# A change to a kernel

A Trainium2 kernel in raw Bass. Each change is traced through the code before it is run; then its result is given, and at the end why.

## The inputs

From the reference program:

~~~python
D_MODEL = 1024
BATCH = 1
SEQ = 2048
DEPTH = 1
DEC_BATCH = 8
DEC_SEQ = 16
PAST_LEN = 1024
CHUNK = 64
Q_BLOCK = 128
FOX_DIM = 64
FOX_HEADS = (D_MODEL // 2) // FOX_DIM
FOX_WIDTH = FOX_HEADS * FOX_DIM
GDN_DK = 128
GDN_DV = 128
GDN_HEADS = (D_MODEL // 2) // GDN_DV
GDN_QK = GDN_HEADS * GDN_DK
GDN_WIDTH = GDN_HEADS * GDN_DV
GDN_CONV_CH = 2 * GDN_QK + GDN_WIDTH
GDN_CONV = 4
MIX_WIDTH = FOX_WIDTH + GDN_WIDTH
D_FF = ((8 * D_MODEL // 3 + 127) // 128) * 128
FFN_CONV = 3
N_IN = 3 * FOX_WIDTH + FOX_HEADS + GDN_CONV_CH + 2 * GDN_HEADS + GDN_WIDTH
EPS = 1e-6
kernel_name = 'hybrid_fox_gdn_convffn_stream_step'
~~~

The reference program's inputs, by name, type and shape:

~~~text
x_prompt: float32 [1, 2048, 1024]
x_sample: float32 [8, 16, 1024]
cache_fox_k: float32 [1, 8, 1024, 8, 64]
cache_fox_v: float32 [1, 8, 1024, 8, 64]
cache_fox_logf: float32 [1, 8, 1024, 8]
state_gdn: float32 [1, 8, 4, 128, 128]
state_gdn_conv: float32 [1, 8, 3, 1536]
state_ffn_conv: float32 [1, 8, 2, 5632]
w_in: float32 [1, 1024, 3600]
b_fox_f: float32 [1, 8]
gdn_conv_w: float32 [1, 4, 1536]
gdn_a_log: float32 [1, 4]
gdn_dt_bias: float32 [1, 4]
gdn_norm_w: float32 [1, 128]
w_o: float32 [1, 1024, 1024]
norm_mix_w: float32 [1, 1024]
norm_ffn_w: float32 [1, 1024]
w_up: float32 [1, 1024, 5632]
ffn_conv_w: float32 [1, 3, 5632]
ffn_conv_b: float32 [1, 5632]
w_down: float32 [1, 2816, 1024]
norm_final_w: float32 [1024]
~~~

## The kernel

This version passes the check below. Parts that the changes do not touch are left out, as marked.

~~~python
from contextlib import ExitStack
import concourse.bass as bass
from concourse import mybir
P = 128
NEG = -1e30
EPS = 1e-6
F32 = mybir.dt.float32
F32R = mybir.dt.float32r
ALU = mybir.AluOpType
ACT = mybir.ActivationFunctionType
AX = mybir.AxisListType
BANK = 512
# ... lines 13 to 15 left out
    def sb(self, name, shape, dt=F32):
        return self.stack.enter_context(self.nc.sbuf_tensor(f"{self.name}_{name}", shape, dt))
# ... lines 18 to 32 left out
def spread(ap, shape):
    return ap.to_broadcast(list(shape))
def make_constants(nc, c, pool, step, later, upto):
    DB, DS = c["DB"], c["DS"]
    def keep(t, pattern, base, mult, fill=0.0, op=ALU.is_ge):
        step(nc.gpsimd.affine_select(out=t, in_=t, pattern=pattern, base=base, channel_multiplier=mult,
                                     compare_op=op, fill=fill))
# ... lines 40 to 75 left out
def project(nc, c, io, bank):
    ph = Phase(nc, "proj")
    D, FW, FH, GC, GH, GW, CW = (c[k] for k in ("D", "FW", "FH", "GC", "GH", "GW", "CW"))
    DB, DS, SEQ, NT = c["DB"], c["DS"], c["SEQ"], c["NT"]
# ... lines 80 to 87 left out
    HB = KD // 2
# ... lines 89 to 105 left out
        whole, ph.stack = ph.stack, lent
        raw_h, raw_l = (ph.sb(n, [P, KD, TOK]) for n in ("raw_h", "raw_l"))
        ph.stack = whole
# ... lines 109 to 163 left out
        name, at, skip = outs[p]
# ... lines 165 to 177 left out
    with nc.Block() as block:
# ... lines 179 to 300 left out
        def _(act):
# ... lines 302 to 307 left out
            def first_hi(h):
                act.wait_ge(w0_scaled, h + 1)
                nc.scalar.copy(wh[:, 0, k_half(h), 0:halves], w[:, k_half(h), 0:halves]).then_inc(w0_hi, 1)
# ... lines 311 to 315 left out
            def split_hi(p):
# ... lines 317 to 322 left out
                nc.scalar.copy(wh[:, p % 2, :, 0:n], w[:, :, 0:n]).then_inc(w_hi, 1)
            def row_out(p, t):
# ... lines 325 to 328 left out
                if p in gate_cols:
                    at, many, to = gate_cols[p]
                    nc.scalar.copy(gy[:, t, to:to + many], bank[:, 2 + r % 2, at:at + many]).then_inc(gates_read, 1)
# ... lines 332 to 348 left out
            def gates():
                act.wait_ge(gate_v, 4)
                nc.scalar.activation(gy[:], gy[:], ACT.Exp, scale=-1.0).then_inc(gate_a, 1)
# ... lines 352 to 354 left out
                nc.scalar.activation(gout[:, :, GH:], gln[:, :, FH + GH:], ACT.Exp, scale=-1.0).then_inc(gate_a, 1)
# ... lines 356 to 362 left out
                act.dma_start(io["gb_tok"][SEQ:, :], gout[:, NT - 1]).then_inc(gates_stored, 16)
# ... lines 364 to 396 left out
        def _(dve):
# ... lines 398 to 408 left out
            def keep_lo(t):
                for h in range(2):
                    dve.wait_ge(xh_ready, 2 * t + (h + 1))
                    at = slice(h * HB, (h + 1) * HB), slice(t * P, (t + 1) * P)
                    nc.vector.tensor_tensor(xl[:, at[0], at[1]], bank[:, h, :].rearrange("p (k t) -> p k t", t=P),
                                            xh[:, at[0], at[1]], ALU.subtract).then_inc(xl_ready, 1)
# ... lines 415 to 427 left out
            def gates():
                sh = [P, NT, NS]
                dve.wait_ge(gates_read, 2 * NT)
                nc.vector.tensor_tensor(gy[:], gy[:], spread(sign[:].unsqueeze(1), sh), ALU.mult).then_inc(gate_v, 1)
                dve.wait_ge(gate_v, 1)
                nc.vector.tensor_tensor(gy[:], gy[:], spread(shift[:].unsqueeze(1), sh), ALU.add).then_inc(gate_v, 1)
# ... lines 434 to 510 left out
        def _(pool):
# ... lines 512 to 535 left out
            pool.sem_inc(ident_ready, 1)
# ... lines 537 to 546 left out
            pool.sem_inc(consts_ready, 1)
# ... lines 548 to 555 left out
        at = next(programs[n], None)
# ... lines 557 to 563 left out
class Delta:
    PERIOD = 72.0
    def __init__(self, ph, nc, c, io, bank, banks, r):
        self.nc, self.c, self.io, self.bank, self.r = nc, c, io, bank, r
        GH, GC, DV, DB, SEQ = (c[k] for k in ("GH", "GC", "DV", "DB", "SEQ"))
# ... lines 569 to 586 left out
        self.LT, self.AT, self.X, self.XT, self.x0 = (wide(n) for n in ("LT", "AT", "X", "XT", "x0"))
        self.S, self.oc, self.mixed = (wide(n) for n in ("S", "oc", "mixed"))
        self.wn, self.nwT, self.dl = self.kb, self.qn, self.kn
        self.dec, self.osq, self.on = self.dx, self.dx, self.x0
# ... lines 591 to 619 left out
    def sync(self, sp):
        s, io, GH, NC = self.s, self.io, self.GH, self.NC
        DV, FW, DB = (self.c[k] for k in ("DV", "FW", "DB"))
# ... lines 623 to 665 left out
    def tensor(self, pe):
        s, c, GH = self.s, self.c, self.GH
        DB, DS = c["DB"], c["DS"]
        ident = c["ident"][:]
# ... lines 670 to 677 left out
        def decay(t):
            tri, mask = (c["tri_s"], self.r.mask_s) if self.streams(t) else (c["tri"], self.r.mask)
# ... lines 680 to 753 left out
        for t in range(self.NC + 1):
# ... lines 755 to 797 left out
            for n in range(1, self.levels(t)):
# ... lines 799 to 801 left out
                pairs(t, 1, self.LT, self.X, "w_mm")
                if n >= 2:
# ... lines 804 to 806 left out
                    for h in range(GH):
                        mm = pe.transpose(self.at(t, 0, h), self.X[:, h, :], ident)
# ... lines 809 to 824 left out
    def scalar(self, act):
        s, c, nc, GH, DV = self.s, self.c, self.nc, self.GH, self.c["DV"]
        for t in range(self.NC + 1):
# ... lines 828 to 845 left out
            for n, (dst, r, due) in enumerate(((self.knT, 2, 10.4), (self.kbT, 0, 11.4), (self.qnT, 2, 14.0),
# ... lines 847 to 849 left out
                nc.scalar.copy(dst[:], self.heads(t, r)).then_inc(s["unitT_out"], 1)
            yield at + 18.6
            act.wait_ge(s["x0_mm"], t + 1)
            nc.scalar.copy(self.X[:], self.heads(t, 1)).then_inc(s["x_ready"], 1)
            for n in range(2, self.levels(t)):
                yield self.level_at(t, n) + 2.6
                act.wait_ge(s["xt_mm"], (self.LEVELS - 2) * t + n - 1)
                nc.scalar.copy(self.XT[:], self.heads(t, 0)).then_inc(s["xt_ready"], 1)
# ... lines 858 to 861 left out
            if self.streams(t):
                yield end + 6.5
                act.wait_ge(s["dlT_mm"], 1)
                nc.scalar.copy(self.dlT[:], self.heads(t, 1)).then_inc(s["dlT_ready"], 1)
                yield end + 15.0
                act.wait_ge(s["oT_mm"], 1)
                nc.scalar.copy(self.oT[:], self.heads(t, 2)).then_inc(s["oT_ready"], 1)
# ... lines 869 to 871 left out
            nc.scalar.copy(self.oc[:], self.heads(t, 1 if self.streams(t) else 2)).then_inc(s["o_out"], 1)
            act.wait_ge(s["o_out"], t + 1)
            nc.scalar.activation(self.osq[:], self.oc[:], ACT.Square).then_inc(s["o_sq"], 1)
    def gpsimd(self, pool):
# ... lines 876 to 880 left out
        def weigh_z(t):
            pool.wait_ge(s["z_loaded"], 16 * t + 16)
            after(pool, s["mix_ready"], t)
            nc.gpsimd.tensor_tensor(self.zn[:], self.z[:], spread(self.gnorm[:].unsqueeze(1), [P, GH, DV]), ALU.mult) \
# ... lines 885 to 903 left out
        for t in range(self.NC + 1):
# ... lines 905 to 913 left out
            nc.gpsimd.tensor_tensor(self.x0[:], self.LT[:], spread(c["level0_t"][:].unsqueeze(1), [P, GH, P]), ALU.mult) \
                .then_inc(s["pool_x0"], 1)
            pool.wait_ge(s["pool_x0"], t + 1)
            nc.gpsimd.tensor_tensor(self.XT[:], self.x0[:], spread(c["ident"][:].unsqueeze(1), [P, GH, P]), ALU.add) \
# ... lines 918 to 922 left out
    def vector(self, dve):
        s, c, nc, GH, DB = self.s, self.c, self.nc, self.GH, self.c["DB"]
        tt, V = nc.vector.tensor_tensor, ALU.mult
# ... lines 926 to 928 left out
        for t in range(self.NC + 1):
# ... lines 930 to 934 left out
            tt(gs[:, 2 * GH:], gs[:, GH:2 * GH], gs[:, 0:GH], ALU.subtract).then_inc(s["gsum_v"], 1)
            yield at + 3.6
            dve.wait_ge(s["decay_mm"], t + 1)
            tt(self.dx[:], self.heads(t, 2), self.per_head(gs[:, 0:GH]), ALU.subtract).then_inc(s["decay_v"], 1)
            yield at + 4.0
            dve.wait_ge(s["squares_ready"], 2 * t + 2)
            nc.vector.tensor_reduce(self.ss[:], self.sq[:], AX.X, ALU.add).then_inc(s["sumsq_ready"], 1)
            yield at + 6.0
            dve.wait_ge(s["tok_turned"], 3 * t + 3)
            tt(self.vb[:], self.heads(t, 2), self.per_head(gb[:, GH:]), V).then_inc(s["scaled_ready"], 1)
# ... lines 945 to 949 left out
            tt(self.f_kb[:], unit[:, GH:], gb[:, GH:], V).then_inc(s["fac_v"], 1)
            tt(self.f_bG[:], gb[:, GH:], ex[:, 0:GH], V).then_inc(s["fac_v"], 1)
            dve.wait_ge(s["fac_v"], 4 * t + 1)
            tt(self.f_qG[:], self.f_q[:], ex[:, 0:GH], V).then_inc(s["fac_v"], 1)
            yield at + 8.4
            tt(self.kn[:], self.heads(t, 0), self.per_head(unit[:, GH:]), V).then_inc(s["scaled_ready"], 1)
            yield at + 9.2
            dve.wait_ge(s["fac_v"], 4 * t + 4)
            tt(self.kb[:], self.heads(t, 0), self.per_head(self.f_kb[:]), V).then_inc(s["scaled_ready"], 1)
            yield at + 10.0
            tt(self.qn[:], self.heads(t, 1), self.per_head(self.f_q[:]), V).then_inc(s["scaled_ready"], 1)
            yield at + 10.8
            tt(self.qG[:], self.heads(t, 1), self.per_head(self.f_qG[:]), V).then_inc(s["scaled_ready"], 1)
# ... lines 963 to 965 left out
            tt(self.LT[:], self.heads(t, 1), self.dec[:], V).then_inc(s["lt_ready"], 1)
            yield at + 17.0
            dve.wait_ge(s["kk_mm"], 2 * t + 2)
            tt(self.AT[:], self.heads(t, 2), self.dec[:], V).then_inc(s["lt_ready"], 1)
            for n in range(1, self.levels(t)):
# ... lines 971 to 973 left out
                tt(self.wn[:], self.heads(t, 1), spread(c["level"][n][:].unsqueeze(1), [P, GH, P]), V) \
# ... lines 975 to 977 left out
                if n < self.levels(t) - 1:
                    tt(self.X[:], self.heads(t, 2), self.X[:], ALU.add).then_inc(s["x_ready"], 1)
                else:
                    tt(self.XT[:], self.heads(t, 2), self.XT[:], ALU.add).then_inc(s["xt_last"], 1)
# ... lines 982 to 992 left out
            else:
# ... lines 994 to 1000 left out
                nc.vector.tensor_reduce(self.so[:], self.osq[:], AX.X, ALU.add).then_inc(s["o_sum"], 1)
        t = self.NC
        end = self.last_at(t)
        for b in range(DB):
# ... lines 1005 to 1013 left out
            if b == 1:
                dve.wait_ge(s["o_sq"], t + 1)
                nc.vector.tensor_reduce(self.so[:], self.osq[:], AX.X, ALU.add).then_inc(s["o_sum"], 1)
class Prompt:
    SPEED = 0.62
    LEAD = 8.0
    KC, KM = 66, 98
    def __init__(self, ph, nc, c, io, bank, banks, r, streams):
        self.nc, self.c, self.io, self.bank, self.r, self.streams = nc, c, io, bank, r, streams
        self.rows, self.keys, self.out = banks[0:2], banks[2:4], banks[4]
        FH, FD, SEQ = (c[k] for k in ("FH", "FD", "SEQ"))
        NB = SEQ // P
        self.FH, self.FD, self.NB, self.NG = FH, FD, NB, NB // 4
        self.groups = FH * self.NG
        assert 2 * FD == P and NB * FH == P and 4 * P == BANK
        self.ktok, self.qtok = ph.sb("p_ktok", [P, NB, P]), ph.sb("p_qtok", [P, NB, P])
        self.v = ph.sb("p_v", [P, 2, NB, FD + 1])
        self.k_hi, self.k_lo, self.q_both, self.q_hi = (ph.sb("p_" + n, [rows, 2, SEQ], F32R) for n, rows in (
            ("k_hi", P), ("k_lo", self.KM), ("q_both", P), ("q_hi", self.KM)))
        self.f, self.before = (ph.sb("p_" + n, [P, NB, FH]) for n in ("f", "before"))
        self.cneg, self.c_left = ph.sb("p_cneg", [P, FH, NB]), ph.sb("p_c_left", [P, FH, NB])
# ... lines 1035 to 1046 stand in the diff
    def width(self, G, b):
        return BANK - P * max(0, b - 4 * (G % self.NG))
    def blocks(self, G):
        return 4 * (G % self.NG + 1)
    def row_width(self, G, i, j):
        return (i + 1) * P if j == G % self.NG else BANK
    def set_times(self):
        def cost(G):
            first = sum(self.row_width(G + 1, i, j) for i in range(4) for j in range((G + 1) % self.NG + 1)) \
                if G + 1 < self.groups else 0
            return 2.65e-3 * sum(self.width(G, b) for b in range(self.blocks(G))) + 0.95e-3 * first + 1.6 + \
                (0.5 * 4 if G % self.NG in (1, 2) else 0.0)
        self.group_at, at = [], 34.0
        for G in range(self.groups):
# ... lines 1061 to 1065 left out
        for G in range(self.groups):
# ... lines 1067 to 1073 left out
        for G in range(self.groups):
            h, g = divmod(G, self.NG)
# ... lines 1076 to 1083 left out
                                 (("k", "q")[g - 1], h + 1, n)))
        self.uses = sorted(uses)
        self.use = {tag: n for n, (_, tag) in enumerate(self.uses)}
    def row_bank(self, r):
        return self.bank[:, self.rows[r % 2], :]
    def sync(self, sp):
        s, io, FD, NB, SEQ = self.s, self.io, self.FD, self.NB, self.c["SEQ"]
# ... lines 1091 to 1097 stand in the diff
            cols = slice(h * FD, (h + 1) * FD)
            for e in range(2):
                sp.dma_start(self.qtok[:, :, e * FD:(e + 1) * FD], io["q_tok"][0:SEQ, cols].rearrange(in_head, p=P)) \
                    .then_inc(s["q_loaded"], 16)
        def load_v(h):
            sp.dma_start(self.v[:, h % 2, :, 0:FD], io["v_p"][:, h * FD:(h + 1) * FD].rearrange(in_head, p=P)) \
                .then_inc(s[f"v_loaded{h % 2}"], 16)
        def load_c(h):
            sp.dma_start(self.k_lo[FD:FD + 2, h % 2].bitcast(F32), io["c_rows"][:, h, :]) \
# ... lines 1107 to 1119 stand in the diff
            h, g = divmod(G, self.NG)
            yield self.group_at[G] + 3.0
            if g == 0 and h + 1 < self.FH:
                sp.wait_ge(s["row_mm"], self.use["q", h, 3] + 1)
                load_k(h + 1)
                load_q(h + 1)
                if h >= 1:
                    sp.wait_ge(s["pv_mm"], self.first_key[G])
                load_v(h + 1)
# ... lines 1129 to 1131 left out
                yield self.group_at[G] + 12.0
                self.store(sp, G - 1)
        yield self.end + 14.0
        self.store(sp, self.groups - 1)
        for a in range(2):
            sp.wait_ge(s[f"o_stored{a}"], 16 * (self.groups // 2))
    def first_scalar(self, act):
# ... lines 1139 to 1157 stand in the diff
        sp.dma_start(self.io["mix_tok"][g * BANK:(g + 1) * BANK, h * self.FD:(h + 1) * self.FD]
                     .rearrange("(n p) d -> p n d", p=P), self.o[:, G % 2]).then_inc(self.s[f"o_stored{G % 2}"], 16)
    def rows_tensor(self, pe):
        s, c, NB, FD = self.s, self.c, self.NB, self.FD
        ident = c["ident"][:]
        def sums(r):
            out = self.row_bank(r)[:, 0:P]
            pe.wait_ge(s["f_loaded"], 16)
            pe.wait_ge(s["f_step"], NB)
# ... lines 1167 to 1169 left out
        def turn_sums(r):
            pe.wait_ge(s["c_ready"], 2)
            pe.transpose(self.row_bank(r)[:, 0:P], self.c_top[:].bitcast(F32).rearrange("p h n -> p (h n)"), ident)
            pe.transpose(self.row_bank(r)[:, P:2 * P], self.c_left[:].rearrange("p h n -> p (h n)"), ident) \
                .then_inc(s["row_mm"], 1)
        def turn_in(r, kind, h, n):
            if n == 0:
                pe.wait_ge(s["k_loaded" if kind == "k" else "q_loaded"], 32 * h + 32)
            src = self.ktok if kind == "k" else self.qtok
            for b in range(4):
                mm = pe.transpose(self.row_bank(r)[:, b * P:(b + 1) * P], src[:, 4 * n + b, :], ident)
            mm.then_inc(s["row_mm"], 1)
        def logits(r, G, i, j):
            h, g = divmod(G, self.NG)
            a, wide = h % 2, self.row_width(G, i, j)
# ... lines 1185 to 1191 stand in the diff
            pe.matmul(out, self.q_both[:, a, cols], self.k_hi[:, a, keys], start=True, stop=False)
            mm = pe.matmul(out, self.q_hi[0:self.KC, a, cols], self.k_lo[0:self.KC, a, keys], start=False, stop=j < g)
            if j == g:
                mm = pe.matmul(out[:, wide - P:], self.r.ident[:], self.r.causal[:], start=False, stop=True)
            mm.then_inc(s["row_mm"], 1)
# ... lines 1197 to 1203 stand in the diff
            pe.wait_ge(s["oT_ready"], G + 1)
            for i in range(4):
                mm = pe.transpose(self.row_bank(r)[:, i * (FD + 1):(i + 1) * (FD + 1)], self.oT[:, i * P:(i + 1) * P],
                                  c["ident"][0:FD + 1, 0:FD + 1])
            mm.then_inc(s["row_mm"], 1)
        for r, (at, tag) in enumerate(self.uses):
            yield at
            after(pe, s["row_free"], r - 1)
# ... lines 1212 to 1221 left out
    def keys_tensor(self, pe):
        s = self.s
        for (G, b), at in self.key_at.items():
            h, g = divmod(G, self.NG)
# ... lines 1226 to 1231 left out
            if b == 0:
                pe.wait_ge(s["row_free"], self.use["m", G] + 1)
            after(pe, s["p_ready"], u - 1)
            pe.matmul(out, self.k_hi[:, a, keys], self.q_both[:, a, cols], start=True, stop=False)
            mm = pe.matmul(out, self.k_lo[:, a, keys], self.q_hi[:, a, cols], start=False, stop=b < 4 * g)
            if b >= 4 * g:
                mm = pe.matmul(out[:, 0:P], self.r.causal[:], self.r.ident[:], start=False, stop=True)
            mm.then_inc(s["key_mm"], 1)
    def values_tensor(self, pe):
        s = self.s
        for (G, b), at in self.key_at.items():
            h, g = divmod(G, self.NG)
# ... lines 1244 to 1251 left out
    def rows_scalar(self, act):
        s, nc, FD = self.s, self.nc, self.FD
        for r, (at, tag) in enumerate(self.uses):
            bank = self.row_bank(r)
            if tag[0] in ("k", "q"):
# ... lines 1257 to 1259 left out
                act.wait_ge(s["row_mm"], r + 1)
                if n == 0 and h >= 2:
                    act.wait_ge(s["key_mm"], self.first_key[(h - 1) * self.NG])
                if kind == "k":
                    nc.scalar.copy(self.k_hi[:, h % 2, cols], bank).then_inc(s["hi_ready"], 1)
                else:
                    nc.scalar.mul(self.q_both[:, h % 2, cols], bank, float(FD) ** -0.5)
# ... lines 1267 to 1281 stand in the diff
                nc.scalar.copy(self.c_top[:], self.cneg[:]).then_inc(s["c_ready"], 1)
    def keys_scalar(self, act):
        s, nc = self.s, self.nc
        for (G, b), at in self.key_at.items():
            u, wide = self.first_key[G] + b, self.width(G, b)
            yield at + 1.6
            act.wait_ge(s["key_mm"], u + 1)
            after(act, s["pv_mm"], u - 2)
            nc.scalar.activation(self.pT[:, u % 3, BANK - wide:BANK], self.bank[:, self.keys[u % 2], BANK - wide:BANK],
                                 ACT.Exp).then_inc(s["p_ready"], 1)
    def out_scalar(self, act):
        s, nc = self.s, self.nc
        for G in range(self.groups):
            yield self.key_at[G, self.blocks(G) - 1] + 5.0
            act.wait_ge(s["pv_mm"], self.first_key[G] + self.blocks(G))
            if G >= 1:
                act.wait_ge(s["row_mm"], self.use["o", G - 1] + 1)
            nc.scalar.copy(self.oT[:], self.bank[0:self.FD + 1, self.out, :]).then_inc(s["oT_ready"], 1)
    def vector(self, dve):
        s, nc, NB, FD = self.s, self.nc, self.NB, self.FD
        tt = nc.vector.tensor_tensor
        def keep_lo(r, kind, h, n):
            a, cols = h % 2, slice(n * BANK, (n + 1) * BANK)
            dve.wait_ge(s["hi_ready"], 8 * h + (4 if kind == "q" else 0) + n + 1)
            if kind == "k":
                tt(self.k_lo[0:FD, a, cols], self.row_bank(r)[0:FD], self.k_hi[0:FD, a, cols], ALU.subtract) \
                    .then_inc(s["row_free"], 1)
            else:
                rows = self.q_both[FD:P, a, cols]
                nc.vector.scalar_tensor_tensor(rows, self.row_bank(r)[FD:P], float(FD) ** -0.5, rows.bitcast(F32),
                                               ALU.mult, ALU.subtract).then_inc(s["row_free"], 1)
        def row_max(r, G, i, j):
            g = G % self.NG
            dve.wait_ge(s["row_mm"], r + 1)
            if i == 0 and j == 0 and G >= 2:
                dve.wait_ge(s["row_mm"], self.use["m", G - 2] + 1)
            nc.vector.tensor_reduce(self.low[:, G % 2, i, j:j + 1], self.row_bank(r)[:, 0:self.row_width(G, i, j)],
# ... lines 1319 to 1331 stand in the diff
            dve.wait_ge(s["row_mm"], r + 1)
            nc.vector.reciprocal(self.inv[:, a, :], turned[:, :, FD]).then_inc(s["inv_ready"], 1)
            dve.wait_ge(s["inv_ready"], G + 1)
            if G >= 2:
                dve.wait_ge(s[f"o_stored{a}"], 16 * (G // 2))
# ... lines 1337 to 1343 stand in the diff
            dve.wait_ge(s["f_step"], n)
            tt(self.before[:, n, :], self.before[:, n - 1, :], self.f[:, n - 1, :], ALU.add).then_inc(s["f_step"], 1)
        for r, (at, tag) in enumerate(self.uses):
            if tag == ("c", 0):
                yield at + 2.0
                dve.wait_ge(s["row_mm"], r + 1)
                nc.vector.tensor_scalar(self.cneg[:], self.row_bank(r)[:, 0:P].rearrange("p (n h) -> p h n", h=self.FH),
                                        -1.0, None, ALU.mult).then_inc(s["row_free"], 1)
                yield at + 4.0
                dve.wait_ge(s["c_ready"], 1)
                tt(self.c_left[:], self.cneg[:], self.c_top[:].bitcast(F32), ALU.subtract).then_inc(s["c_ready"], 1)
            elif tag == ("c", 1):
                yield at + 2.0
                dve.wait_ge(s["row_mm"], r + 1)
                nc.vector.tensor_copy(self.c_rows[:], self.row_bank(r)[:, 0:2 * P].rearrange("p (e t) -> p e t", t=P)) \
                    .then_inc(s["row_free"], 1)
# ... lines 1360 to 1371 left out
class Sample:
    PERIOD = 33.0
    def __init__(self, ph, nc, c, io, bank, banks):
        self.nc, self.c, self.io, self.bank = nc, c, io, bank
        self.turned, self.logit, self.last = banks[0:2], banks[2:4], banks[4]
        FH, FD, FW, DB, DS, PAST = (c[k] for k in ("FH", "FD", "FW", "DB", "DS", "PAST"))
# ... lines 1378 to 1384 left out
        self.s = {n: ph.sem("s_" + n) for n in (
            "new_loaded new_turned new_ready k_loaded0 k_loaded1 f_loaded v_loaded0 v_loaded1 q_ready f_step suffix_mm "
            "suffix_ready rows_mm rows_out kt_mm kt_out_v kt_out_a s_mm s_out max_ready p_ready inv_ready pt_mm pt_out_v pt_out_a "
            "pv_mm o_out o_ready o_stored").split()}
    def place(self, sb, prompt, lent):
        c, NP, NK = self.c, self.NP, self.NK
        FH, FD, FW, DB, DS, PAST = (c[k] for k in ("FH", "FD", "FW", "DB", "DS", "PAST"))
# ... lines 1392 to 1395 left out
        self.q_tok, self.k_tok, self.f_new = sb("q_tok", [P, FW]), sb("k_tok", [P, FW]), sb("f_new", [P, 32 + FH])
# ... lines 1397 to 1399 left out
        self.logits, self.low = sb("logits", [P, PAST + DS]), sb("low", [P, 3])
        self.neg_max, self.row_sum, self.inv_sum = sb("nmax", [P, 1]), sb("rsum", [P, 1]), sb("inv", [P, 2])
        self.pT, self.pT_new = sb("pT", [P, NK, P]), sb("pT_new", [DS, P])
        self.all_heads = self.q_tok[:].rearrange("p (h d) -> p h d", d=FD)
# ... lines 1404 to 1412 left out
    def gpsimd_first(self, pool):
        cf = self.io["cache_fox_logf"].rearrange("l b (n p) h -> p (l b n) h", p=P)
        pool.dma_start(self.f.rearrange("p b n h -> p (b n) h"), cf).then_inc(self.s["f_loaded"], 16)
    def sync(self, sp):
        s, io, DB, DS, SEQ, FD = self.s, self.io, self.c["DB"], self.c["DS"], self.c["SEQ"], self.c["FD"]
        ck = io["cache_fox_k"].rearrange("l b (n p) h d -> (l b) p n (h d)", p=P)
        cv = io["cache_fox_v"].rearrange("l b (n p) h d -> (l b) p n (h d)", p=P)
        def load_k(b):
            if b >= 2:
                sp.wait_ge(s["kt_mm"], self.NK * (b - 1))
            sp.dma_start(self.k[b % 2][:], ck[b]).then_inc(s[f"k_loaded{b % 2}"], 16)
        def load_v(b):
            if b >= 2:
                sp.wait_ge(s["pv_mm"], b - 1)
            sp.dma_start(self.v[:, b % 2], cv[b]).then_inc(s[f"v_loaded{b % 2}"], 16)
            sp.dma_start(self.v_new[:, b % 2], io["v_s"][b * DS:(b + 1) * DS, :]).then_inc(s[f"v_loaded{b % 2}"], 16)
        def store(b):
            sp.wait_ge(s["o_ready"], b + 1)
            rows = slice(SEQ + b * DS, SEQ + (b + 1) * DS)
# ... lines 1432 to 1436 left out
        sp.wait_ge(self.prompt.s["row_free"], len(self.prompt.uses))
        for dst, src in ((self.q_tok[:], io["q_tok"][SEQ:, :]), (self.k_tok[:], io["k_s"]),
# ... lines 1439 to 1441 left out
        load_v(0)
        load_v(1)
        for b in range(DB):
            if b + 2 < DB:
# ... lines 1446 to 1448 left out
                load_v(b + 2)
# ... lines 1450 to 1455 left out
    def tensor(self, pe):
        s, c, NP, NK, DB, DS = self.s, self.c, self.NP, self.NK, self.c["DB"], self.c["DS"]
        ident = c["ident"][:]
        def suffix_sums():
            pe.wait_ge(s["f_loaded"], 16)
            pe.wait_ge(s["f_step"], NK + 2)
# ... lines 1462 to 1466 left out
        def turn_k(b, n):
            if n == 0:
                pe.wait_ge(s[f"k_loaded{b % 2}"], 16 * (b // 2) + 16)
# ... lines 1470 to 1517 left out
        for n in range(NK):
            yield self.begin + 0.4 + 0.7 * n
            if n == 0:
                pe.wait_ge(self.prompt.s["row_free"], len(self.prompt.uses))
# ... lines 1522 to 1524 left out
        for n, src in enumerate((self.q_tok, self.k_tok)):
# ... lines 1526 to 1557 left out
    def turned_out(self, copy, b, n, sem):
        copy(self.kT[:, :, n * P:(n + 1) * P], self.turned_bank(n).rearrange("p (c t) -> p c t", t=P)) \
# ... lines 1560 to 1564 left out
    def scalar(self, act):
# ... lines 1566 to 1568 left out
        nc.scalar.copy(self.sums[:], self.bank[:, self.logit[0]:self.logit[0] + 2, :].rearrange("p a n -> p (a n)")) \
            .then_inc(s["suffix_ready"], 1)
        def k_out(b, n):
            act.wait_ge(s["kt_mm"], NK * b + n + 1)
            after(act, s["s_mm"], 3 * b)
            self.turned_out(nc.scalar.copy, b, n, "kt_out_a")
# ... lines 1575 to 1577 left out
        for b in range(DB):
            yield self.at(b) + 14.0
            act.wait_ge(s["max_ready"], b + 1)
            nc.scalar.activation(self.logits[:], self.logits[:], ACT.Exp, scale=-1.0, bias=self.neg_max[:],
# ... lines 1582 to 1589 left out
            nc.scalar.copy(self.pT[:, 4:, :], self.bank[:, self.logit[1], :].rearrange("p (b k) -> p b k", k=P)) \
# ... lines 1591 to 1595 left out
    def vector(self, dve):
        s, c, nc, NP, NK, DB, DS, FH, FD = (self.s, self.c, self.nc, self.NP, self.NK, self.c["DB"], self.c["DS"],
                                            self.c["FH"], self.c["FD"])
        tt, cp = nc.vector.tensor_tensor, nc.vector.tensor_copy
        PAST, ident = NK * P, c["ident"]
        def parts(b):
# ... lines 1602 to 1607 left out
            nc.vector.tensor_scalar(self.pick[:, a, :].rearrange("p (h q) -> p h q", q=DS),
                                    spread(self.head_of[:].unsqueeze(2), [P, FH, DS]), self.stream_of[:, b:b + 1], None,
                                    ALU.mult).then_inc(s["q_ready"], 1)
        def logits_out(b, n):
# ... lines 1612 to 1615 left out
            nc.vector.tensor_scalar(self.logits[:, at:at + w], self.bank[:, bk, 0:w], -1.0, None, ALU.mult, ALU.min,
                                    accum_out=self.low[:, n:n + 1]).then_inc(s["s_out"], 1)
# ... lines 1618 to 1621 left out
        def out(b):
            dve.wait_ge(s["pv_mm"], b + 1)
            nc.vector.scalar_tensor_tensor(self.all_heads, self.bank[:, self.last, :].rearrange("p (h d) -> p h d", d=FD),
                                           self.inv_sum[:, b % 2:b % 2 + 1],
                                           spread(c["stream_rows"][:].unsqueeze(2), [P, FH, FD]), ALU.mult, ALU.mult) \
                .then_inc(s["o_out"], 1)
            dve.wait_ge(s["o_out"], b + 1)
            nc.vector.tensor_reduce(self.o[:, b, :], self.all_heads.rearrange("p h d -> p d h"), AX.X, ALU.add) \
                .then_inc(s["o_ready"], 1)
        yield 3.0
        nc.vector.tensor_reduce(self.head_of[:], ident[:].rearrange("p (m h) -> p h m", h=FH), AX.X, ALU.add) \
            .then_inc(s["new_ready"], 1)
        nc.vector.tensor_reduce(self.stream_of[:], ident[:].rearrange("p (e b h) -> p b e h", e=2, b=DB), AX.XY, ALU.add) \
            .then_inc(s["new_ready"], 1)
        nc.vector.memset(self.f_after[:, NK - 1, :], 0.0).then_inc(s["f_step"], 1)
        dve.wait_ge(s["f_loaded"], 16)
        for e in range(2):
            rows = self.f_twice.rearrange("p n (e b h) -> p e b n h", e=2, b=DB)
            cp(rows[:, e], self.f).then_inc(s["f_step"], 1)
        for n in range(NK - 2, -1, -1):
            dve.wait_ge(s["f_step"], NK + 1 - n)
            tt(self.f_after[:, n, :], self.f_after[:, n + 1, :], self.f_twice[:, n + 1, :], ALU.add) \
                .then_inc(s["f_step"], 1)
        yield 17.0
        dve.wait_ge(s["suffix_ready"], 1)
        low = self.sums[DB * FH:]
        tt(low, self.bank[DB * FH:, self.logit[0]:self.logit[0] + 2, :].rearrange("p a n -> p (a n)"),
           low.bitcast(F32), ALU.subtract).then_inc(s["suffix_ready"], 1)
        yield self.begin + 0.3
        dve.wait_ge(self.prompt.s["row_free"], len(self.prompt.uses))
# ... lines 1652 to 1655 left out
        cp(self.new_l[0:DS].rearrange("q (h r) -> q h r", r=DS),
           spread(ident[0:DS, 0:DS].unsqueeze(1), [DS, FH, DS])).then_inc(s["new_ready"], 1)
# ... lines 1658 to 1669 left out
        cp(self.new_l[32:].rearrange("k (h r) -> k h r", r=DS),
           spread(ident[32:32 + FH, 32:32 + FH].unsqueeze(2), [FH, FH, DS])).then_inc(s["new_ready"], 1)
# ... lines 1672 to 1675 left out
        cp(self.new_r[0:DS].rearrange("k (b r) -> k b r", r=DS),
           spread(c["causal_s"][0:DS, :].unsqueeze(1), [DS, DB, DS])).then_inc(s["new_ready"], 1)
        for b in range(DB):
# ... lines 1679 to 1683 left out
            nc.vector.tensor_reduce(self.neg_max[:], self.low[:], AX.X, ALU.min).then_inc(s["max_ready"], 1)
# ... lines 1685 to 1704 left out
                .then_inc(s["pt_out_v"], 1)
            for n in (4, 6):
                if b + 1 < DB:
                    yield self.kt_due(b + 1, n)
                    k_out(b + 1, n)
        yield self.at(DB) + 15.0
        dve.wait_ge(s["inv_ready"], DB)
# ... lines 1712 to 1720 stand in the diff
    r = Rounded(ph, c)
    d = Delta(ph, nc, c, io, bank, (0, 1, 2), r)
    t = Sample(ph, nc, c, io, bank, (3, 4, 5, 6, 7))
    with ExitStack() as first:
        whole, ph.stack = ph.stack, first
        p = Prompt(ph, nc, c, io, bank, (3, 4, 5, 6, 7), r, t)
        ph.stack = whole
    t.place(lambda n, *shape: ph.sb("s_" + n, *shape), p, d.S_s)
    with nc.Block() as block:
# ... lines 1730 to 1745 left out
        def _(dve):
            nc.vector.tensor_copy(r.ident[:], c["ident"][:]).then_inc(r.ready, 1)
            nc.vector.tensor_copy(r.causal[:], c["causal"][:]).then_inc(r.ready, 1)
            nc.vector.tensor_copy(r.mask[:], c["decay_mask"][:]).then_inc(r.ready, 1)
            nc.vector.tensor_copy(r.mask_s[:], c["decay_mask_s"][:]).then_inc(r.ready, 1)
            nc.vector.tensor_scalar(r.minus[:], c["ident"][:], -1.0, None, ALU.mult).then_inc(r.ready, 1)
            weave(d.vector(dve), p.vector(dve), t.vector(dve))
    ph.close()
def mix(nc, c, io, bank):
    ph = Phase(nc, "mix")
    D, SEQ, NT = c["D"], c["SEQ"], c["NT"]
    M = c["FW"] + c["GW"]
    KD, KM, HB = D // P, M // P, BANK // P
    ND = D // BANK
    assert KM == 2 * HB and KD == 2 * HB and ND == 2
    w = ph.sb("w", [P, KM, D])
# ... lines 1762 to 1765 left out
    mT, hT = ph.sb("mT", [P, KM, P]), ph.sb("hT", [P, KD, P])
# ... lines 1767 to 1774 left out
    with nc.Block() as block:
# ... lines 1776 to 1795 left out
        def _(pe):
# ... lines 1797 to 1804 left out
            def products(t):
# ... lines 1806 to 1808 left out
                for n in range(ND):
                    for k in range(KM):
                        mm = pe.matmul(bank[:, 2 + n, :], mT[:, k, :], w[:, k, n * BANK:(n + 1) * BANK],
                                       start=(k == 0), stop=(k == KM - 1))
# ... lines 1813 to 1836 left out
        def _(act):
            def norm_factor(t):
# ... lines 1839 to 1842 left out
                nc.scalar.activation(ln_ms[:], ss[:], ACT.Ln, scale=1.0 / D, bias=c["eps"][:]).then_inc(ln_done, 1)
                act.wait_ge(ln_done, t + 1)
                nc.scalar.activation(rs[:], ln_ms[:], ACT.Exp, scale=-0.5).then_inc(rs_ready, 1)
            def copy_in(t):
                act.wait_ge(in_mm, 2 * t + 1)
                nc.scalar.copy(mT[:, 0:HB, :], bank[:, 0, :].rearrange("p (k t) -> p k t", t=P)).then_inc(in_out_a, 1)
            def split_hi(t):
                act.wait_ge(hT_ready, 2 * t + 4)
                nc.scalar.copy(hn_hi[:, :, rows(t)], hT[:]).then_inc(hi_ready, 1)
            act.sem_inc(in_out_a, 1)
# ... lines 1853 to 1864 left out
        def _(dve):
# ... lines 1866 to 1880 left out
            def weigh_out(t):
                for n in range(2):
# ... lines 1883 to 1885 left out
                    nc.vector.tensor_tensor(hT[:, n * HB:(n + 1) * HB, :],
                                            bank[:, 4 + n, :].rearrange("p (k t) -> p k t", t=P),
                                            spread(norm_w[:, n * HB:(n + 1) * HB].unsqueeze(2), [P, HB, P]), ALU.mult) \
                        .then_inc(hT_ready, 1)
            def split_lo(t):
                dve.wait_ge(hi_ready, t + 1)
                nc.vector.tensor_tensor(hn_lo[:, :, rows(t)], hT[:], hn_hi[:, :, rows(t)], ALU.subtract) \
                    .then_inc(split_done, 1)
            dve.sem_inc(in_out_v, 1)
            dve.sem_inc(h_ready, 2)
            dve.sem_inc(hT_ready, 2)
            dve.sem_inc(h_stored, 16)
            dve.sem_inc(split_done, 1)
# ... lines 1899 to 1918 left out
def ffn_up(nc, c, io, bank):
    ph = Phase(nc, "up")
    D, F2, FC, DB, DS, SEQ = (c[k] for k in ("D", "F2", "FC", "DB", "DS", "SEQ"))
# ... lines 1922 to 1924 left out
    TOK, CK = SEQ + P, 436
    chunks = [(n * CK, CK, False) for n in range(4)] + [(4 * CK, TOK - 4 * CK, True)]
    TP = SEQ - 4 * CK
# ... lines 1928 to 1944 left out
        at = (4 * q + n) * P
# ... lines 1946 to 1974 left out
    with nc.Block() as block:
# ... lines 1976 to 2004 left out
        def _(pe):
            pe.sem_inc(s["up_mm"], UNITS)
# ... lines 2007 to 2037 left out
        def _(act):
            act.sem_inc(s["raw_ready"], BANKS_CREDIT)
            for a in range(2):
                act.sem_inc(s[f"g_stored{a}"], 16)
            act.wait_ge(s["setup_ready"], 2 + (NF2 * RS + BANK - 1) // BANK)
            def split_hi(i, a):
# ... lines 2044 to 2046 left out
                nc.scalar.copy(w_parts[:, a, 0], w[:]).then_inc(s["w_hi_ready"], 1)
            def body(i, a, last):
                for n, (col, width, _), unit, slot, stores in each_chunk(i, a):
# ... lines 2050 to 2052 left out
                    for e in range(2):
# ... lines 2054 to 2056 left out
                        for streams, r, _, cols, _ in parts(slot, e, n):
                            if streams:
                                ins = nc.scalar.copy(r[:, :, H2:], src[:, cols].rearrange("p (b r) -> p b r", b=DB))
# ... lines 2060 to 2063 left out
                        nc.scalar.activation(acc[:, slot, e, 0:width], src, ACT.Identity,
                                             scale=vecs[:, 2, at], bias=vecs[:, 3, at]).then_inc(s["raw_ready"], 1)
# ... lines 2066 to 2077 left out
        def _(dve):
# ... lines 2079 to 2085 left out
            dve.sem_inc(s["conv_done"], 4)
# ... lines 2087 to 2140 left out
def ffn_down(nc, c, io, bank):
    ph = Phase(nc, "down")
    D, F2, SEQ = c["D"], c["F2"], c["SEQ"]
    NF, NT, ND = F2 // 2 // P, c["NT"], D // BANK
# ... lines 2145 to 2158 left out
    def step(b, f):
        return b * NF + f
# ... lines 2161 to 2181 left out
    with nc.Block() as block:
# ... lines 2183 to 2241 left out
        def _(act):
            def split(b, f, a):
                if b == 0:
                    act.wait_ge(s[f"w{a}_loaded"], 8 * (f - a) + 16)
                    nc.scalar.copy(w_hi[:, bass.ds(f, 1), :], y[:, 2 + a:3 + a]).then_inc(s["w_hi_ready"], 1)
                act.wait_ge(s[f"g{a}_loaded"], 8 * step(b, f - a) + 16)
                before_step(act, b, f)
                nc.scalar.copy(g_hi[:, a, 0:width(b)], g_raw[:, a, 0:width(b)]).then_inc(s["g_hi_ready"], 1)
# ... lines 2250 to 2265 left out
        def _(dve):
            def split(b, f, a):
                if b == 0:
                    dve.wait_ge(s["w_hi_ready"], f + 1)
                    nc.vector.tensor_tensor(w_lo[:, bass.ds(f, 1), :], y[:, 2 + a:3 + a], w_hi[:, bass.ds(f, 1), :].bitcast(F32),
                                            ALU.subtract).then_inc(s["w_split"], 1)
                dve.wait_ge(s["g_hi_ready"], step(b, f) + 1)
                nc.vector.tensor_tensor(g_lo[:, a, 0:width(b)], g_raw[:, a, 0:width(b)], g_hi[:, a, 0:width(b)].bitcast(F32),
                                        ALU.subtract).then_inc(s["g_split"], 1)
# ... lines 2275 to 2328 left out
def build(nc, arg, out):
    _, SEQ, D = arg["x_prompt"].shape
    DB, DS, _ = arg["x_sample"].shape
    _, _, PAST, FH, FD = arg["cache_fox_k"].shape
    _, _, GH, DK, DV = arg["state_gdn"].shape
    CW, GC = arg["gdn_conv_w"].shape[1:]
# ... lines 2335 to 2343 left out
    io = dict(arg, **scratch)
# ... lines 2345 to 2351 left out
        io[n] = out[i].rearrange("l a t h d -> (l a t) (h d)")
    for n, i in (("logf_p", 4), ("logf_s", 10), ("conv_p", 6), ("ffn_p", 7), ("conv_s", 12), ("ffn_s", 13)):
        io[n] = out[i].rearrange("l a t h -> (l a t) h")
    io["S_p"], io["S_s"] = out[5][0, 0], out[11][0]
    with ExitStack() as whole:
        bank = whole.enter_context(nc.psum_tensor("bank", [P, 8, BANK], F32))
        c["eps"] = whole.enter_context(nc.sbuf_tensor("eps", [P, 1], F32))
        with ExitStack() as constants:
            def sb(name, shape):
                return constants.enter_context(nc.sbuf_tensor(name, shape, F32))
# ... lines 2362 to 2375 left out
def kernel(**inputs):
# ... lines 2377 to 2381 left out
    for name in _INS:
        a = _np.ascontiguousarray(inputs[name])
        arrays[f"in_{name}_dram"] = a
        arg[name] = nc.dram_tensor(f"in_{name}_dram", a.shape, mybir.dt.from_np(a.dtype), kind="ExternalInput").ap()
# ... lines 2386 to 2396 left out
~~~

## The check

Each version is built for the chip and then run in the instruction-level simulator with its race detector on. The run must end, and the outputs must be finite and agree with the reference within bounds. A version can fail by a data race, a semaphore race, a deadlock, NaN or inf, wrong values, a read of memory that it has not written, or a refusal by the build. The simulator fills memory that was never written with NaN and refuses most reads of bytes that still belong to an earlier tile.

## Change 1, to the kernel above

~~~diff
--- before.py
+++ after.py
@@ -1035,12 +1035,11 @@
         self.c_top = ph.sb("p_c_top", [P, FH, NB], F32R)
         self.c_rows = ph.sb("p_c_rows", [P, 2, P], F32R)
         self.low, self.top = ph.sb("p_low", [P, 2, 4, 4]), ph.sb("p_top", [P, 2, 4])
-        self.sel = ph.sb("p_sel", [self.KM, 1])
-        self.top_lo = ph.sb("p_top_lo", [self.KM, BANK], F32R)
+        self.top_parts = ph.sb("p_top_parts", [P, 2, 4, self.KM], F32R)
         self.pT = ph.sb("p_pT", [P, 3, BANK])
         self.oT, self.inv, self.o = ph.sb("p_oT", [FD + 1, BANK]), ph.sb("p_inv", [P, 2, 4]), ph.sb("p_o", [P, 2, 4, FD])
         self.s = {n: ph.sem("p_" + n) for n in (
-            "f_loaded f_step c_ready c_stored k_loaded q_loaded crow_loaded0 crow_loaded1 v_loaded0 v_loaded1 edges_ready sel_ready "
+            "f_loaded f_step c_ready c_stored k_loaded q_loaded crow_loaded0 crow_loaded1 v_loaded0 v_loaded1 edges_ready top_step "
             "row_mm row_free hi_ready top_ready m_ready key_mm p_ready pv_mm oT_ready inv_ready o_stored0 o_stored1"
         ).split()}
         self.set_times()
@@ -1091,7 +1090,7 @@
         in_head = "(n p) d -> p n d"
         def load_k(h):
             cols = slice(h * FD, (h + 1) * FD)
-            for e in range(2):
+            for e in range(2 if h else 1):
                 sp.dma_start(self.ktok[:, :, e * FD:(e + 1) * FD], io["k_p"][:, cols].rearrange(in_head, p=P)) \
                     .then_inc(s["k_loaded"], 16)
         def load_q(h):
@@ -1107,13 +1106,15 @@
                 .then_inc(s[f"crow_loaded{h % 2}"], 16)
         yield -30.0
         load_k(0)
+        yield -19.0
+        load_v(0)
         yield 12.0
         sp.wait_ge(s["row_free"], self.use["c", 1] + 1)
         for e in range(2):
             sp.dma_start(io["c_rows"][e].rearrange("h (n t) -> (h n) t", t=P), self.c_rows[:, e].bitcast(F32)) \
                 .then_inc(s["c_stored"], 16)
         sp.wait_ge(s["c_stored"], 32)
-        sp.wait_ge(s["edges_ready"], 6)
+        sp.wait_ge(s["edges_ready"], 7)
         load_c(0)
         load_c(1)
         for G in range(self.groups):
@@ -1139,19 +1140,22 @@
         s, io, FD, SEQ = self.s, self.io, self.FD, self.c["SEQ"]
         yield -30.0
         act.dma_start(self.f[:], io["logf_p"].rearrange("(n p) h -> p n h", p=P)).then_inc(s["f_loaded"], 16)
-        for e in range(2):
-            act.dma_start(self.qtok[:, :, e * FD:(e + 1) * FD],
-                          io["q_tok"][0:SEQ, 0:FD].rearrange("(n p) d -> p n d", p=P)).then_inc(s["q_loaded"], 16)
-        act.dma_start(self.v[:, 0, :, 0:FD], io["v_p"][:, 0:FD].rearrange("(n p) d -> p n d", p=P)) \
-            .then_inc(s["v_loaded0"], 16)
+        act.dma_start(self.qtok[:, :, 0:FD], io["q_tok"][0:SEQ, 0:FD].rearrange("(n p) d -> p n d", p=P)) \
+            .then_inc(s["q_loaded"], 16)
     def edges(self, pool):
         s, nc, FD = self.s, self.nc, self.FD
         step = Step(pool, s["edges_ready"])
         step(nc.gpsimd.memset(self.v[:, :, :, FD], 1.0))
-        step(nc.gpsimd.memset(self.k_lo[96:98].bitcast(F32), 1.0))
+        step(nc.gpsimd.memset(self.top_parts[:].bitcast(F32), 0.0))
         for a in range(2):
             step(nc.gpsimd.memset(self.k_lo[FD:96, a].bitcast(F32), 0.0))
             step(nc.gpsimd.memset(self.q_hi[FD:96, a].bitcast(F32), 1.0))
+            if a == 0:
+                for tile, loaded in ((self.ktok, s["k_loaded"]), (self.qtok, s["q_loaded"])):
+                    pool.wait_ge(loaded, 16)
+                    nc.gpsimd.tensor_copy(tile[:, :, FD:], tile[:, :, 0:FD]).then_inc(loaded, 16)
+                    pool.wait_ge(loaded, 32)
+        step(nc.gpsimd.memset(self.k_lo[96:98].bitcast(F32), 1.0))
     def store(self, sp, G):
         h, g = divmod(G, self.NG)
         sp.wait_ge(self.s["row_free"], self.use["o", G] + 1)
@@ -1185,7 +1189,7 @@
             cols, keys = slice((4 * g + i) * P, (4 * g + i + 1) * P), slice(j * BANK, j * BANK + wide)
             out = self.row_bank(r)[:, 0:wide]
             if G == 0 and i == 0:
-                pe.wait_ge(s["edges_ready"], 6)
+                pe.wait_ge(s["edges_ready"], 7)
             if g == 0 and i == 0:
                 pe.wait_ge(s["row_free"], self.use["q", h, 3] + 1)
                 pe.wait_ge(s[f"crow_loaded{a}"], 16 * (h // 2) + 16)
@@ -1197,7 +1201,7 @@
         def maxima(r, G):
             pe.wait_ge(s["top_ready"], G + 1)
             for i in range(4):
-                mm = pe.matmul(self.row_bank(r)[:, i * P:(i + 1) * P], spread(self.top[:, G % 2, i:i + 1], [P, P]),
+                mm = pe.matmul(self.row_bank(r)[0:self.KM, i * P:(i + 1) * P], self.top_parts[:, G % 2, i, :],
                                self.r.minus[:], start=True, stop=True)
             mm.then_inc(s["row_mm"], 1)
         def turn_out(r, G):
@@ -1267,15 +1271,10 @@
                     nc.scalar.mul(self.q_hi[0:FD, h % 2, cols], bank[0:FD], float(FD) ** -0.5) \
                         .then_inc(s["hi_ready"], 1)
             elif tag[0] == "m":
-                G = tag[1]
-                yield at + 1.6
+                h, g = divmod(tag[1], self.NG)
+                yield at + 1.0
                 act.wait_ge(s["row_mm"], r + 1)
-                if G >= 1:
-                    act.wait_ge(s["row_free"], self.use["m", G - 1] + 1)
-                else:
-                    act.wait_ge(s["sel_ready"], 1)
-                nc.scalar.activation(self.top_lo[96:98], bank[96:98], ACT.Copy, scale=self.sel[96:98]) \
-                    .then_inc(s["m_ready"], 1)
+                nc.scalar.copy(self.q_hi[96:98, h % 2, g * BANK:(g + 1) * BANK], bank[96:98]).then_inc(s["m_ready"], 1)
             elif tag == ("c", 0):
                 yield at + 3.0
                 act.wait_ge(s["row_free"], r + 1)
@@ -1319,13 +1318,17 @@
                                     AX.X, ALU.max).then_inc(s["row_free"], 1)
             if i == 3 and j == g:
                 dve.wait_ge(s["row_free"], r + 1)
-                nc.vector.tensor_reduce(self.top[:, G % 2, :], self.low[:, G % 2, :, 0:g + 1], AX.X, ALU.max) \
-                    .then_inc(s["top_ready"], 1)
+                top, hi, lo = self.top[:, G % 2, :], self.top_parts[:, G % 2, :, 96], self.top_parts[:, G % 2, :, 97]
+                nc.vector.tensor_reduce(top, self.low[:, G % 2, :, 0:g + 1], AX.X, ALU.max).then_inc(s["top_step"], 1)
+                if G == 0:
+                    dve.wait_ge(s["edges_ready"], 7)
+                dve.wait_ge(s["top_step"], 2 * G + 1)
+                nc.vector.tensor_copy(hi, top).then_inc(s["top_step"], 1)
+                dve.wait_ge(s["top_step"], 2 * G + 2)
+                tt(lo, top, hi.bitcast(F32), ALU.subtract).then_inc(s["top_ready"], 1)
         def maxima(r, G):
-            h, g = divmod(G, self.NG)
             dve.wait_ge(s["m_ready"], G + 1)
-            tt(self.q_hi[96:98, h % 2, g * BANK:(g + 1) * BANK], self.row_bank(r)[96:98],
-               self.top_lo[96:98].bitcast(F32), ALU.subtract).then_inc(s["row_free"], 1)
+            dve.sem_inc(s["row_free"], 1)
         def normalise(r, G):
             a = G % 2
             turned = self.row_bank(r)[:, 0:4 * (FD + 1)].rearrange("p (n d) -> p n d", d=FD + 1)
@@ -1337,7 +1340,6 @@
             tt(self.o[:, a], turned[:, :, 0:FD], spread(self.inv[:, a, :].unsqueeze(2), [P, 4, FD]), ALU.mult) \
                 .then_inc(s["row_free"], 1)
         yield -10.0
-        nc.vector.tensor_copy(self.sel[96:98], self.c["ident"][96:98, 97:98]).then_inc(s["sel_ready"], 1)
         nc.vector.memset(self.before[:, 0, :], 0.0).then_inc(s["f_step"], 1)
         dve.wait_ge(s["f_loaded"], 16)
         for n in range(1, NB):
@@ -1712,9 +1714,8 @@
         out(DB - 1)
 class Rounded:
     def __init__(self, ph, c):
-        self.ident, self.causal, self.mask, self.mask_s = (ph.sb("r_" + n, [P, P], F32R) for n in (
-            "ident", "causal", "mask", "mask_s"))
-        self.minus = ph.sb("r_minus", [P, P])
+        self.ident, self.causal, self.mask, self.mask_s, self.minus = (ph.sb("r_" + n, [P, P], F32R) for n in (
+            "ident", "causal", "mask", "mask_s", "minus"))
         self.ready = ph.sem("r_ready")
 def heads(nc, c, io, bank):
     ph = Phase(nc, "heads")
~~~

### Trace

1. The diff, hunk by hunk.
   - `sel` and `top_lo` go; `top_parts` [P, 2, 4, 98] F32R comes; `sel_ready` becomes `top_step`.
   - `load_k(0)` issues one DMA instead of two.
   - Sync gains `load_v(0)` at -19 and waits `edges_ready` 7.
   - `first_scalar` issues one q DMA and no v DMA.
   - `edges` zeroes `top_parts`, copies half of `ktok` and `qtok` on GpSimd, and moves the `k_lo[96:98]` memset last.
   - `logits` waits for 7.
   - `maxima` on TensorE uses `top_parts` as stationary and writes 98 partitions of the row bank.
   - ScalarE copies `bank[96:98]` straight to `q_hi[96:98]`.
   - VectorE splits the maximum into hi and lo, and its `maxima` becomes a bare `sem_inc`.
   - `minus` becomes F32R.

2. Does `edges_ready` reach 7? The steps are the v memset (1), `top_parts` (2), for a=0 two (4), for a=1 two (6), and `k_lo[96:98]` (7). The two `tensor_copy` calls are not wrapped in `step`. All three printed waits say 7, so the count agrees.

3. Loads of head 0. `turn_in` waits `32 * h + 32`, that is 32 for h=0. The DMA brings `k_loaded` to 16; GpSimd passes `pool.wait_ge(loaded, 16)`, copies columns 0:64 to 64:128, and its `.then_inc(loaded, 16)` gives 32. `q_loaded` runs the same way with ScalarE's DMA. For h=1 two DMAs give 64, as `turn_in` expects; for h=7 the wait is 256 and the total 32+7*32=256.
   - Can a later DMA satisfy an early wait? `load_k(1)` and `load_q(1)` come after `row_mm >= use["q", 0, 3] + 1`, and those transposes stand behind both values of 32. No other increment is in flight.
   - The same wait also orders the overwrite of `ktok` and `qtok` after the GpSimd copy and the transposes.
   - The copy stays within each partition and touches SBUF only, which GpSimd may do. The Trainium skill's overview gives compute increments as 1; here a compute instruction adds 16. The kernel's `sem_inc(h_stored, 16)` shows only the standalone form, so a builder refusal is a residual doubt, with no printed line that refuses it.

4. Can GpSimd's new waits form a cycle? The k DMA is Sync's first prompt item at -30 with no wait before it; the q DMA is ScalarE's at -30, behind only the f DMA. Neither printed path needs `edges_ready` first; Sync waits for 7 only at 12.0, after issuing the load. The weave around them (lines 1730 to 1745) is left out. No cycle shows.

5. V load. `load_v(0)` adds 16 to `v_loaded0`, exactly as the removed ScalarE DMA did. It writes columns 0:64 while the memset writes column 64, so the bytes are disjoint. `load_v(1)` still uses the other slot.

6. The split on VectorE. For G=0: reduce gives `top_step` 1, wait `2*0+1`; copy gives 2, wait `2*0+2`; subtraction then raises `top_ready` to 1. For G=5: waits 11 and 12, with ten increments from earlier groups. For the last G=31: waits 63 and 64. Every same-engine read-after-write has its wait, which the Trainium skill's VectorE page requires. The strided writes start at column 96 or 97 with step 98 words, legal in SBUF.
   - Who writes columns 0 to 95? The memset in `edges`, before `edges_ready` 7; VectorE waits for that at G=0 before overwriting 96 and 97, and TensorE is behind `top_ready`.
   - Reuse of slot G%2: at G=2, `row_max` with i=j=0 waits `row_mm >= use["m", 0] + 1`, so the matmuls that read slot 0 have finished.

7. The matmul. Stationary is [128, 98], moving is `minus` [128, 128], both F32R now; output [98, 128] in columns i*128, four pieces filling one 2 KiB bank. Each has `start=True` and none accumulates, so the cleared bits do no harm. Row m, column n is -`top_parts[n, m]`: row 96 is -hi, row 97 is -lo, rows 0 to 95 are zero. `minus` is written by `tensor_scalar` into its F32R tile, so it is rounded; 1 and -1 are exact.

8. Is the value the same as before? The old `sel` was `ident[96,97]=0` and `ident[97,97]=1`, so row 96 held the rounded -max and row 97 the rounded remainder. The copy now writes the same pair into `q_hi[96:98]`. `k_lo[96:98]` is 1.0, so the key logits lose the same maximum. The row logits use only 0:66 and are untouched. ScalarE reads PSUM at partition 96, inside the 98 written.

9. Who orders `q_hi[96:98]` before the key matmuls? `m_ready` comes from the ScalarE copy itself; VectorE waits `m_ready >= G + 1`, then `dve.sem_inc(s["row_free"], 1)`; `keys_tensor` waits `use["m", G] + 1`. Reuse by head h is covered because ScalarE's head-h k copy waited for `key_mm` of head h-2.

10. Can the bare `sem_inc` overtake an earlier VectorE increment of `row_free`? The Trainium skill's PSUM page warns that a sequencer increment does not wait for dispatched work. If use r-1 is the final row maximum of G, it cannot: `dve.wait_ge(s["row_free"], r + 1)` in `row_max` precedes `top_ready`, then the matmul, `m_ready`, and this increment. If some other use stands between, matmul r itself only requires `after(pe, s["row_free"], r - 1)`, so use r-1 could in principle be unfinished and the count could stand in for it. The schedule deciding that is in left-out lines 1061 to 1083. The printed dependence makes the adjacent case fully ordered, and no printed line places another use between.

11. Space. `top_parts` takes 3136 bytes per partition, `top_lo` gave back 2048 and `sel` a few; growth is about 1.1 KiB, and the total cannot be formed. `Sample.place` reuses the prompt's region only behind the full `row_free` count, which still totals one increment per use.

12. Forecast. Counts, roundings, slot reuse and first writers all close. The riskiest new access is the key matmuls' read of `q_hi[96:98]`, closed by `m_ready` followed by `row_free`. What remains is the bare increment of step 10 and the increment of 16 in step 3; neither is shown to fail. The version is expected to pass.

Verdict before the run: it passes the check (chance of passing: 72 in 100).

### Result

The version failed with a semaphore race.

~~~text
SemaphoreRace: DVE (I-18347) increments semaphore 200:heads_p_row_free from 16 to 17 and is not ordered after PE (I-8450)'s wait for it >= 16, which can be met by DVE (I-18345) (incremented it to 16) and also by this update: on hardware the wait may pass after either.
~~~

## Trying a fix

Step 10 found this fault. The bare `dve.sem_inc` (likely I-18347, 16 to 17) may overtake I-18345, an earlier use's increment to 16. The PE wait for 16 cannot tell them apart. The repair must order the bare increment after all `r` earlier ones.

~~~diff
--- before.py
+++ after.py
@@ -1329,4 +1329,5 @@
         def maxima(r, G):
             dve.wait_ge(s["m_ready"], G + 1)
+            dve.wait_ge(s["row_free"], r)
             dve.sem_inc(s["row_free"], 1)
         def normalise(r, G):
~~~

Use r raises `row_free` from r to r + 1, so the wait for r puts the bare increment after every increment that the PE wait counted. Those come from earlier VectorE uses in the same generator, so no cycle should arise, and no count or byte changes. The remaining risk is a second fault hidden behind this one, such as the GpSimd copies, or the removed ScalarE wait. Both appear ordered. Chance of passing: 88 in 100.

The patched version passed the check.

The pass confirms that the wait for `r` removes the reported race, and the check found nothing further; the patched version was not run on a chip. It cures the fault: the earlier increments now come before the bare one. That no cycle arises rests partly on left-out lines 1360 to 1371. VectorE gives up queueing later work behind use r-1 at this point. Placed before the `m_ready` wait, the same line would also serve.

## Why change 1 failed

The deciding rule is the Trainium skill's PSUM page: a sequencer semaphore operation waits only until earlier work is dispatched, while an increment attached to an engine instruction fires on its completion. Before the change, `tt(...).then_inc(s["row_free"], 1)` was queued engine work behind the earlier uses. A chip could be harmed: uses 15 and 17 share `self.rows[1]`, so PE may write a bank that VectorE still reads (not run).

The trace in hindsight. Step 10 went wrong. It raised the exact hazard and gave the right condition, then dropped it with "no printed line places another use between". Adjacency was assumed without a line that enforces it.

Printed lines spoke against that. `row_max` guards `low` with `if i == 0 and j == 0 and G >= 2:` and waits for `use["m", G - 2]`, so group G's row maxima may run before the maximum of G-1. `cost(G)` also charges the next group's `row_width(G + 1, i, j)` work to group G.

Step 9 holds: `q_hi[96:98]` is ordered before the key matmuls; the fault lies in the reuse of the row bank, which step 9 does not treat. Step 12 then listed the increment as a doubt and still forecast a pass. The other doubt, the increment of 16 in step 3, was unfounded for this check: the patched version keeps it and passes.

To carry over. When a change replaces a counted increment attached to an engine instruction by a bare `sem_inc`, take each wait that the bare increment could help to meet early. Show that the bare increment is ordered after that wait, or after the increments that the wait counted; a wait on another semaphore does not prove the latter by itself, but does if its chain runs through them.
